# A change to a kernel

A Trainium2 kernel in raw Bass for eight cores. Each change is traced through the code before it is run; then its result is given, and at the end why.

## The inputs

From the reference program:

~~~python
D_MODEL = 1024
BATCH = 1
SEQ = 1024
DEPTH = 1
CHUNK = 64
Q_BLOCK = 128
EPS = 1e-6
A_HEADS = 8
A_HEAD_DIM = 64
A_Q_LORA = 256
A_KV_LORA = 256
IDX_HEADS = 8
IDX_DIM = 64
IDX_TOPK_MAX = 256
ATTN_SCALE = A_HEAD_DIM ** -0.5
IDX_SCALE = (IDX_HEADS * IDX_DIM) ** -0.5
B_HEADS = 4
B_HEAD_DIM = 128
B_QK = B_HEADS * B_HEAD_DIM
CONV_WIDTH = 4
REL_BUCKETS = 32
REL_MAX_DIST = 128
MEM_LEN = 256
X_HEADS = 4
X_HEAD_DIM = 128
P_HEADS = 8
N_KEYS = 128
N_EXPERTS = N_KEYS * N_KEYS
P_TOPK = 16
P_QDIM = 256
P_TOKEN_BLOCK = 128
COL_WIDTHS = (A_Q_LORA, A_KV_LORA, IDX_DIM, IDX_HEADS, B_QK, B_QK, B_QK, B_QK, B_HEADS, B_HEADS)
IN_COLS = sum(COL_WIDTHS)
MIX_WIDTH = A_HEADS * A_HEAD_DIM + B_HEADS * B_HEAD_DIM
kernel_name = 'hybrid_dsa_gdn_peer_block'
~~~

The reference program's inputs, by name, type and shape, before any split over the cores:

~~~text
x: float32 [1, 1024, 1024]
mem: float32 [1, 256, 1024]
g_mix: float32 [1, 1024]
w_in: float32 [1, 1024, 2640]
g_cq: float32 [1, 256]
g_ckv: float32 [1, 256]
g_kidx: float32 [1, 64]
w_uq: float32 [1, 256, 8, 64]
w_iq: float32 [1, 256, 8, 64]
w_uk: float32 [1, 256, 8, 64]
w_uv: float32 [1, 256, 8, 64]
rel_bias: float32 [32, 8]
conv_w: float32 [1, 4, 1536]
A_log: float32 [1, 4]
dt_bias: float32 [1, 4]
g_onorm: float32 [1, 128]
w_out: float32 [1, 1024, 1024]
g_cross: float32 [1, 1024]
g_mem: float32 [1, 1024]
wq_x: float32 [1, 1024, 4, 128]
wk_x: float32 [1, 1024, 4, 128]
wv_x: float32 [1, 1024, 4, 128]
wo_x: float32 [1, 4, 128, 1024]
g_ffn: float32 [1, 1024]
w_pq: float32 [1, 1024, 8, 256]
sub_keys: float32 [1, 8, 2, 128, 128]
u_emb: float32 [1, 16384, 1024]
v_emb: float32 [1, 16384, 1024]
g_final: float32 [1024]
~~~

## The kernel

This version passes the check below. Parts that the changes do not touch are left out, as marked.

~~~python
from contextlib import ExitStack, contextmanager
import math
import numpy as np
import concourse.bass as bass
from concourse import mybir
P = 128
CORES = 8
D_MODEL, SEQ = 1024, 1024
NT = SEQ // P
OWN = NT - 1
DK = D_MODEL // P
CHUNK = 64
EPS = 1e-6
A_HEADS, A_DIM, A_LORA = 8, 64, 256
IDX_HEADS, IDX_DIM, TOPK = 8, 64, 256
B_HEADS, B_DIM = 4, 128
B_QK = B_HEADS * B_DIM
CONV = 4
MEM, X_HEADS, X_DIM = 256, 4, 128
P_HEADS, N_KEYS, P_TOPK = 8, 128, 16
N_EXPERTS = N_KEYS * N_KEYS
REL_BUCKETS, REL_MAX_DIST = 32, 128
NEAR = 2 * P
NREL = 3 * P
COL_IDX = 2 * A_LORA
COL_QKV = COL_IDX + IDX_DIM + IDX_HEADS
COL_Z = COL_QKV + 3 * B_QK
COL_AB = COL_Z + B_QK
IN_COLS = COL_AB + 2 * B_HEADS
L_IDX = A_LORA
L_W = L_IDX + IDX_DIM
# ... lines 32 to 42 stand in the diff
INADMISSIBLE = -2e30
F32 = mybir.dt.float32
U32 = mybir.dt.uint32
F32R = mybir.dt.float32r
ALU = mybir.AluOpType
ACT = mybir.ActivationFunctionType
AX = mybir.AxisListType
# ... lines 50 to 55 left out
class Order:
    def __init__(self, eng, sem, base=0):
        self.eng, self.sem, self.base, self.n = eng, sem, base, 0
    def then(self, ins):
        self.n += 1
        ins.then_inc(self.sem, 1)
        self.eng.wait_ge(self.sem, self.base + self.n)
def bcast(ap, axis, n):
    shape = list(ap.shape)
    shape.insert(axis, n)
    return ap.unsqueeze(axis).to_broadcast(shape)
def wait(eng, sem, value):
    if not isinstance(value, int) or value > 0:
        eng.wait_ge(sem, value)
# ... lines 70 to 74 left out
        last = pe.matmul(out, lhsT=ll, rhs=rh, start=False, stop=(k == chunks - 1))
    return last
def inputs(nc, a, hT, hL, lat, cq, ssq, zs, xkT, xv, ident, loads):
# ... lines 78 to 84 left out
    with ExitStack() as ctx:
        sb = lambda n, sh, dt=F32: ctx.enter_context(nc.sbuf_tensor(n, sh, dt))
# ... lines 87 to 95 left out
        for at, p in ((3, 1), (6, 2), (9, 3)):
# ... lines 97 to 116 left out
        def memory_load(eng, j):
            if j >= 2:
                eng.wait_ge(s["kv_mm"], j - 1)
# ... lines 120 to 153 left out
        def _(pe):
            def turn(n):
                pe.wait_ge(s["scaled"], n + 1)
                if n >= 2:
                    if n - 2 < MT:
                        pe.wait_ge(s["turned"], n - 1)
                    else:
                        pe.wait_ge(s["lowed"], n - 1 - MT)
                for k in range(DK):
                    last = pe.transpose(pst[:, n % 2, k * P:(k + 1) * P], rows[:, n % NB, k * P:(k + 1) * P], ident)
                last.then_inc(s["transposed"], 1)
# ... lines 165 to 185 left out
        def _(act):
# ... lines 187 to 199 left out
            def turn(n):
                if n + 1 < N and n != MT - 1:
                    roots(n + 1)
                if n == MT + 1:
                    high(0)
                if n == N - 3:
                    high(1)
                act.wait_ge(s["transposed"], n + 1)
                out = memT[:, :, toks(n)] if n < MT else hT[:, :, toks(tiles[n - MT])]
                act.activation(out, pst[:, n % 2, :].rearrange("p (k n) -> p k n", k=DK), ACT.Copy).then_inc(s["turned"], 1)
                if n == MT - 1:
                    roots(n + 1)
# ... lines 212 to 290 left out
    at = COL_QKV + ("qkv".index(kind) * B_HEADS + h) * P
    return slice(at, at + P)
def project_delta(nc, a, hT, hL, wc, nat, qn, ident, score, top8, adm):
# ... lines 294 to 305 left out
    with ExitStack() as ctx:
        sb = lambda n, sh, dt=F32: ctx.enter_context(nc.sbuf_tensor(n, sh, dt))
        wch, wcl = sb("pj_wch", [P, 2, DK, P], F32R), sb("pj_wcl", [P, 2, DK, P], F32R)
        conv = sb("pj_conv", [P, 2, SEQ])
        square = sb("pj_square", [P, NT, P])
# ... lines 311 to 318 left out
        before = lambda c: sum(len(parts_of(i)) for i in range(c))
# ... lines 320 to 365 left out
        def _(act):
            def chunk_high(c):
                if c >= 2:
                    act.wait_ge(s[f"wc_loaded{c % 2}"], 16 * (c // 2))
                    act.wait_ge(s["chunk_done"], before(c - 1))
                act.activation(wch[:, c % 2], wc[:, c % 2], ACT.Copy).then_inc(s["wc_high"], 1)
            def token_major_out(c):
                src = pst[:, c % 2, :].rearrange("p (t n) -> p t n", t=NT)
                if normed[c]:
                    wait(act, s["squared"], normed_to(c) - 1)
                for i, part in enumerate(parts_of(c)):
                    act.wait_ge(s["nat_done"], before(c) + i + 1)
                    tiles = slice(part.start // P, part.stop // P)
                    if not normed[c]:
                        act.activation(nat[:, tiles, B_HEADS + chunks[c][1], :], src[:, tiles], ACT.Copy).then_inc(s["value_staged"], 1)
# ... lines 381 to 385 left out
            def last_tap(c, i):
                act.wait_ge(s["chunk_done"], before(c) + i + 1)
                if c >= 2:
                    act.wait_ge(s["nat_done"], before(c - 1))
                part = parts_of(c)[i]
                src = slice(QT - P, QT) if is_q[c] else part
                act.activation(conv[:, c % 2, part], psn[:, c % 2, src], ACT.Copy, scale=cw[:, place[c], CONV - 1:CONV]).then_inc(s["tap_done"], 1)
            def silu(c, i):
                act.wait_ge(s["conv_done"], before(c) + i + 1)
# ... lines 395 to 431 left out
        def _(dve):
            order = Order(dve, s["conv_step"])
            rounds = top_rounds(dve, order, score, top8, adm, range(ROUNDS_FIRST, ROUNDS_LAST))
            def fill(n):
                for _ in range(n):
                    next(rounds, None)
            def stage_out(c):
# ... lines 439 to 445 left out
                else:
                    dve.tensor_tensor(nat[:, :, chunks[c][1], :], src, bcast(rinv[:, r, :], 2, P), ALU.mult).then_inc(s["key_staged"], 1)
# ... lines 448 to 450 left out
            for c in range(CH):
                for i, part in enumerate(parts_of(c)):
                    fill(FILLS[c][i])
                    dve.wait_ge(s["tap_done"], before(c) + i + 1)
                    for tap in reversed(range(CONV - 1)):
# ... lines 456 to 458 left out
                        else:
                            first = max(part.start, back)
                            out, src = conv[:, c % 2, first:part.stop], psn[:, c % 2, first - back:part.stop - back]
                        ins = dve.scalar_tensor_tensor(out, src, cw[:, place[c], tap:tap + 1], out, ALU.mult, ALU.add)
                        if tap:
                            order.then(ins)
# ... lines 465 to 470 left out
            for turned in range(last_long(CH), CH):
                stage_out(turned)
            fill(TOPK)
def shape_constants():
    i = np.arange(P)
    same = (i[:, None] // CHUNK) == (i[None, :] // CHUNK)
    j_le_i = i[:, None] <= i[None, :]
# ... lines 478 to 484 stand in the diff
    large = exact + (np.log(np.maximum(n, exact).astype(np.float32) / np.float32(exact)) / np.float32(math.log(REL_MAX_DIST / exact)) * np.float32(half - exact)).astype(np.int32)
    bucket = np.where(rel > 0, half, 0) + np.where(n < exact, n, np.minimum(large, half - 1))
    b = np.arange(REL_BUCKETS)[:, None]
    relhot = (b == bucket[None, :]).astype(np.float32) - (b == half - 1).astype(np.float32)
    f = lambda z: np.ascontiguousarray(z).astype(np.float32)
# ... lines 490 to 499 stand in the diff
    m = np.zeros((P, SEQ), np.float32)
    m[:, :(CORES - 1 - core) * P] = INADMISSIBLE
    m[:CHUNK, SEQ - CHUNK:] = INADMISSIBLE
    return m
def prepare(nc, a, lat, cq, ssq, relb, gains, consts, tri, adm, keysT, qT, latT, score, top8, gatings, early):
    beta, g, eg, etail, dch, beg = gatings
    H, B = IDX_HEADS, B_HEADS
    with ExitStack() as ctx:
        sb = lambda n, sh, dt=F32: ctx.enter_context(nc.sbuf_tensor(n, sh, dt))
# ... lines 509 to 514 left out
        widx = sb("sp_widx", [P, H])
        dtb, alog = sb("sp_dtb", [P, B]), sb("sp_alog", [P, B])
        size, soft, gate, sums = sb("sp_size", [P, NT, B]), sb("sp_soft", [P, NT, B]), sb("sp_gate", [P, NT, B]), sb("sp_sums", [P, 4, NT, B])
# ... lines 518 to 548 left out
        def _(act):
            act.wait_ge(s["eps_ready"], 1)
            act.activation(root[:, 0:NT + 1], ssq[:, 0:NT + 1], ACT.Sqrt, bias=epst[:, 0:1], scale=1.0 / A_LORA)
            act.activation(root[:, NT + 1:], ssq[:, NT + 1:], ACT.Sqrt, bias=epst[:, 0:1], scale=1.0 / IDX_DIM).then_inc(s["rooted"], 1)
            for i, (src, tiles, gain, out) in enumerate(banks):
                act.wait_ge(s["transposed"], i + 1)
                act.activation(out, ps[:, i % USED, 0:len(tiles) * P], ACT.Copy, scale=gains[:, gain:gain + 1]).then_inc(s["lat_ready"], 1)
            def gates():
                act.activation(beta[:, :, :], lat[:, :, L_B:L_B + B], ACT.Sigmoid).then_inc(s["beta_ready"], 1)
                act.wait_ge(s["rows_loaded"], 32)
                act.activation(alog[:, :], alog[:, :], ACT.Exp).then_inc(s["alog_done"], 1)
# ... lines 560 to 562 left out
                act.activation(soft[:, :, :], size[:, :, :], ACT.Exp, scale=-1.0).then_inc(s["negexp_done"], 1)
# ... lines 564 to 571 left out
                act.activation(dch[:, :, :, :], sums[:, 2:4], ACT.Exp).then_inc(s["exps_done"], 1)
# ... lines 573 to 581 left out
            for i in range(index_from, nj):
                name, lhsT, rhs, width, out, scale, needs = jobs[i]
                act.wait_ge(s["proj_mm"], i + 1)
                act.activation(out, ps[:, 4 + (i - index_from) % 3, 0:width], ACT.Copy, scale=scale).then_inc(s["evac"], 1)
        @block.tensor
        def _(pe):
            pe.matmul(ps[0:A_HEADS, USED, 0:NREL], lhsT=relb[:, :], rhs=consts["relhot"], start=True, stop=True).then_inc(s["bias_mm"], 1)
# ... lines 589 to 595 left out
            def job(i):
                name, lhsT, rhs, width, out, scale, needs = jobs[i]
                pe.wait_ge(s[name], 16)
                bank = early_bank(i) if i < index_from else 4 + (i - index_from) % 3
                pe.wait_ge(s["lat_ready"], max(needs, bank + 1))
# ... lines 601 to 629 left out
        def _(dve):
# ... lines 631 to 640 left out
            for half in range(2):
                ts = slice(half * 4, half * 4 + 4)
                dve.tensor_tensor(lat[:, ts, 0:A_LORA], lat[:, ts, 0:A_LORA], bcast(rinv[:, ts], 2, A_LORA), ALU.mult).then_inc(s["normed"], 1)
# ... lines 644 to 646 left out
            dve.tensor_tensor(gate[:, :, :], lat[:, :, L_A:L_A + B], row(dtb), ALU.add).then_inc(s["dt_added"], 1)
# ... lines 648 to 651 left out
            def gates():
                dve.wait_ge(s["negexp_done"], 1)
                dve.tensor_scalar(soft[:, :, :], soft[:, :, :], 1.0, None, ALU.add).then_inc(s["plus_one_done"], 1)
# ... lines 655 to 657 left out
                dve.scalar_tensor_tensor(soft[:, :, :], gate[:, :, :], 0.0, soft[:, :, :], ALU.max, ALU.add).then_inc(s["soft_ready"], 1)
# ... lines 659 to 664 left out
                dve.tensor_copy(sums[:, :, :, :].rearrange("p a t h -> p (a t h)"), ps[:, USED, 0:4 * NT * B]).then_inc(s["sums_ready"], 1)
                dve.wait_ge(s["sums_ready"], 1)
                dve.tensor_copy(g[:, :, :], sums[:, 0])
                dve.tensor_tensor(etail[:, :, :], sums[:, 1], sums[:, 0], ALU.subtract).then_inc(s["tail_ready"], 1)
# ... lines 669 to 678 left out
            for h in range(H):
                dve.wait_ge(s["relu_done"], h + 1)
                dve.scalar_tensor_tensor(score, dots_[:, h % 3, :], widx[:, h:h + 1], score if h else adm, ALU.mult, ALU.add).then_inc(s["relu_used"], 1)
                dve.wait_ge(s["relu_used"], h + 1)
                next(steps, None)
            for _ in top_rounds(dve, order, score, top8, adm, range(ROUNDS_FIRST)):
                pass
def mixers(nc, a, heads, gatings, nat, qn, zs, score, top8, adm, mix, spare, consts, late):
# ... lines 687 to 712 stand in the diff
        psS = ps[:, 4:6, :].rearrange("p a n -> p (a n)")
        psO = ps[:, 7, :]
# ... lines 715 to 725 stand in the diff
            sp.dma_start(shifted.rearrange("p (h c) -> p h c", h=H), bass.AP(a["bias_rows"].tensor, 0, [[1, P], [NREL, H], [1, NEAR]])).then_inc(s["shifted_loaded"], 16)
            sp.dma_start(gon[:, :], a["g_onorm"].partition_broadcast(P)).then_inc(s["gon_loaded"], 16)
            keys_place, tile_places = late
            sp.wait_ge(s["k_mm"], NT)
            for t, (dst, src) in enumerate(tile_places):
                sp.wait_ge(s["side_ready"], t + 1)
                sp.dma_start(dst, src).then_inc(s["late"], 16)
            sp.wait_ge(s["dots_mm"], H)
# ... lines 734 to 736 left out
        def _(pe):
            def dots(h):
                if h >= 1:
                    pe.wait_ge(s["logit_done"], h)
                for c in range(0, SEQ, 512):
                    last = pe.matmul(psS[:, c:c + 512], lhsT=qT[rows_of(h), h // 2, :], rhs=keysT[rows_of(h), h // 2, c:c + 512], start=True, stop=True)
                last.then_inc(s["dots_mm"], 1)
            def each(out, lhsT, rhs):
                for h in range(B):
                    last = pe.matmul(out[:, h], lhsT=lhsT(h), rhs=rhs(h), start=True, stop=True)
                return last
            row_bank, kk_bank = (bank[5], bank[7]), (bank[6], bank[3])
            def k_transposed(t):
                for h in range(B):
                    last = pe.transpose(bank[4][:, h], nat[:, t, h, :], ident)
                last.then_inc(s["k_mm"], 1)
                wait(pe, s["dexp_ready"], t - 1)
                for h in range(B):
                    last = pe.matmul(row_bank[t % 2][:, h], lhsT=g[:, t, h:h + 1].to_broadcast([P, P]), rhs=ident, start=True, stop=True)
                last.then_inc(s["row_mm"], 1)
            k_transposed(0)
            for t in range(NT):
                pe.wait_ge(s["kT_ready"], t + 1)
                if t + 1 < NT:
                    k_transposed(t + 1)
                wait(pe, s["m_ready"], t - 1)
                each(kk_bank[t % 2], lambda h: kT_[:, t % 2, h, :], lambda h: kT_[:, t % 2, h, :]).then_inc(s["kk_mm"], 1)
# ... lines 764 to 766 left out
            pe.wait_ge(s["dexp_ready"], NT)
# ... lines 768 to 771 left out
            pe.wait_ge(s["m_ready"], NT)
            each(bank[6], lambda h: qT_[:, h, :], lambda h: kT_[:, OWN % 2, h, :]).then_inc(s["qk_mm"], 1)
            pe.wait_ge(s["shifted_loaded"], 16)
            for j in range(4):
                last = pe.matmul(ps[:, j, :], lhsT=consts["flip"], rhs=shifted[:, j * 512:(j + 1) * 512], start=True, stop=True)
            last.then_inc(s["bias_mm"], 1)
            pe.wait_ge(s["intra_ready"], 1)
            for h in range(B):
                last = pe.transpose(bank[4][:, h], intra[:, h, :], ident)
            last.then_inc(s["intraT_mm"], 1)
            def transpose_probs(n, half):
                pe.wait_ge(s["exp_done"], n + 1)
                wait(pe, s["prob_ready"], 2 * n + half)
                for j in range(HALF_T):
                    last = pe.transpose(bank[6][:, j], logit[n % 2][:, (half * HALF_T + j) * P:(half * HALF_T + j + 1) * P], ident)
                last.then_inc(s["prob_mm"], 1)
            def weigh_values(n):
                pe.wait_ge(s["prob_ready"], 2 * n + 2)
                if n == 0:
                    pe.wait_ge(s["v_ready"], NT)
# ... lines 792 to 818 stand in the diff
            def carry_v(t, c):
                r = slice(c * CHUNK, (c + 1) * CHUNK)
                pe.wait_ge(s["wT_ready"], t + 1)
                pe.wait_ge(s["state_ready"], 2 * t + c + 1)
                for h in range(B):
                    last = pe.matmul(bank[3][r, h], lhsT=wT[:, h, r], rhs=state[:, c, h, :], start=True, stop=True)
                last.then_inc(s["vp_mm"], 1)
            def carry_state(t, c):
                r = slice(c * CHUNK, (c + 1) * CHUNK)
                pe.wait_ge(s["vnew_ready"], 2 * t + c + 1)
                if t < OWN or c == 0:
                    for h in range(B):
                        last = pe.matmul(bank[3][:, h], lhsT=ktail[r, t % 2, h, :], rhs=vnew[r, h, :], start=True, stop=True)
                    last.then_inc(s["kv_mm"], 1)
# ... lines 833 to 885 stand in the diff
                act.wait_ge(s["k_mm"], t + 1)
                if t >= 2:
                    act.wait_ge(s["kk_mm"], t - 1)
                act.activation(kT_[:, t % 2], bank[4], ACT.Copy).then_inc(s["kT_ready"], 1)
                act.wait_ge(s["dexp_ready"], t + 1)
                act.activation(decay[:, t % 2], decay[:, t % 2], ACT.Exp).then_inc(s["decay_ready"], 1)
            act.wait_ge(s["q_mm"], 1)
            act.activation(qT_[:, :, :], bank[4], ACT.Copy)
            act.activation(qdT[:, :, :], bank[5], ACT.Copy).then_inc(s["qT_ready"], 1)
            act.wait_ge(s["bias_mm"], 1)
            act.activation(near[:, :, :].rearrange("p h c -> p (h c)"), ps[:, 0:4, :].rearrange("p a n -> p (a n)"), ACT.Copy).then_inc(s["near_ready"], 1)
            act.wait_ge(s["intraT_mm"], 1)
            act.activation(intraT[:, :, :], bank[4], ACT.Copy).then_inc(s["intraT_ready"], 1)
            for t in range(NT):
                act.wait_ge(s["v_mm"], t + 1)
                act.activation(v[:, t, :], ps[:, 6 + t % 2, :], ACT.Copy).then_inc(s["v_ready"], 1)
            def probs_out(n, half):
                act.wait_ge(s["prob_mm"], 2 * n + half + 1)
# ... lines 904 to 940 stand in the diff
                    pool.wait_ge(s["dexp_ready"], t - 1)
                pool.tensor_tensor(dmg[:, t % 2], bcast(dmask, 1, B), wide(g, t), ALU.add).then_inc(s["dmg_ready"], 1)
            def weighed(t):
                pool.wait_ge(s["decay_ready"], t + 1)
                if t >= 2:
                    pool.wait_ge(s["m_ready"], t - 1)
                pool.tensor_tensor(dstr[:, t % 2], decay[:, t % 2], wide(beta, t), ALU.mult).then_inc(s["dstr_ready"], 1)
# ... lines 948 to 953 left out
            def spread(t):
                e = t % 2
                if t >= 2:
                    pool.wait_ge(s["uw_mm"], t - 1)
                elif t == 0:
                    pool.wait_ge(s["bias_mm"], 1)
                mask = bcast(consts["submask"].rearrange("p (b j) -> p b j", b=NSUB), 1, B)
                for w in range(2):
                    own = subinv[:, w, :, t * B:(t + 1) * B].rearrange("p j h -> p h j")
                    last = pool.tensor_tensor(inv[:, e, w].rearrange("p h (b j) -> p h b j", b=NSUB), bcast(own, 2, NSUB), mask, ALU.mult)
                last.then_inc(s["inv_spread"], 1)
                pool.tensor_tensor(vb[:, e], nat[:, t, B:], wide(beta, t), ALU.mult)
                pool.tensor_tensor(kbg[:, e], nat[:, t, 0:B], wide(beg, t), ALU.mult)
# ... lines 967 to 978 stand in the diff
        @block.vector
        def _(dve):
            order = Order(dve, s["vorder"])
            def decay_logs(t):
                dve.wait_ge(s["dmg_ready"], t + 1)
                dve.wait_ge(s["row_mm"], t + 1)
                if t >= 2:
                    dve.wait_ge(s["dstr_ready"], t - 1)
                dve.tensor_tensor(decay[:, t % 2], dmg[:, t % 2], (bank[5], bank[7])[t % 2], ALU.subtract).then_inc(s["dexp_ready"], 1)
            rounds = top_rounds(dve, order, score, top8, adm, range(ROUNDS_LAST, TOPK // 8))
            def fill(n):
                for _ in range(n):
                    next(rounds, None)
            fill(3)
            decay_logs(0)
            for t in range(NT):
                if t + 1 < NT:
                    decay_logs(t + 1)
                fill(1 if t % HALF_T < HALF_T - 1 else 0)
# ... lines 998 to 1053 stand in the diff
                if h >= 2:
                    dve.wait_ge(s["prob_mm"], 2 * (h - 1))
                dve.tensor_tensor(logit[h % 2], psS, score, ALU.add).then_inc(s["logit_done"], 1)
            def largest(h):
                x = logit[h % 2]
# ... lines 1059 to 1089 stand in the diff
            dve.wait_ge(s["orinv_ready"], 1)
            dve.tensor_tensor(mix[:, W4:].rearrange("p (h n) -> p h n", n=P), o[:, :, :], bcast(orinv[:, :], 2, P), ALU.mult)
def inverse_root(pool, order, out, squares, power):
    order.then(pool.tensor_tensor(out, squares[:, 0:1], squares[:, 1:2], ALU.add))
    order.then(pool.tensor_scalar(out, out, 1.0 / D_MODEL, EPS, ALU.mult, ALU.add))
    order.then(pool.tensor_tensor(out, out, power, ALU.pow))
def cross_attention(nc, mix, x, w, ident, first, first_loaded, late, late_loaded, wq, wo, kT, v, gain_cross, gain_ffn, places, outT, squares_out):
    H, SCALE = X_HEADS, X_DIM ** -0.5
    HALF_K = DK // 2
    with ExitStack() as ctx:
        sb = lambda n, sh: ctx.enter_context(nc.sbuf_tensor(f"ca_{n}", sh, F32))
        xqT = sb("xqT", [P, H, P])
        oT = sb("oT", [P, H, P])
        mixT, xT = (places[0][:, i] for i in range(2))
        prob = places[1][:, 0, :].rearrange("p (h n) -> p h n", h=H)
        probT = places[1][:, 1, :].rearrange("p (h m n) -> p h m n", h=H, m=2)
        junk = places[2]
        largest, nmax, rsum, rinv = (sb(n, [P, H]) for n in ("largest", "nmax", "rsum", "rinv"))
# ... lines 1108 to 1116 left out
        def _(sp):
            sp.dma_start(*first).then_inc(first_loaded, 16)
# ... lines 1119 to 1121 left out
        def _(pe):
# ... lines 1123 to 1133 left out
            for half in range(2):
                for k in range(DK):
                    last = pe.matmul(ps[:, 2 + half, :], lhsT=mixT[:, k, :], rhs=half_of(w[:, k, :], half), start=(k == 0), stop=(k == DK - 1))
                last.then_inc(s["y_mm"], 1)
# ... lines 1138 to 1157 left out
            last.then_inc(s["o_mm"], 1)
            pe.wait_ge(s["oT_ready"], 1)
            pe.wait_ge(first_loaded, 16)
            for half in range(2):
                for h in range(H):
                    last = pe.matmul(ps[:, 2 + half, :], lhsT=oT[:, h, :], rhs=half_of(wo[:, h, :], half), start=(h == 0), stop=(h == H - 1))
                last.then_inc(s["y_mm"], 1)
            turn_x(1)
        @block.scalar
        def _(act):
            def squares(norm, sums):
                for half in range(2):
                    act.wait_ge(s["added"], 2 * norm + half + 1)
                    act.activation(junk[:, half, :], half_of(x, half), ACT.Square, accum_out=sums[:, half:half + 1]).then_inc(s["squared"], 1)
            act.wait_ge(s["mix_turned"], 1)
            act.activation(mixT[:, 0:HALF_K, :], by_k(ps[:, 0, :]), ACT.Copy).then_inc(s["mix_evac"], 1)
            squares(0, ssq)
            act.wait_ge(s["q_mm"], 1)
            act.activation(xqT[:, :, :], by_k(ps[:, 4, :]), ACT.Copy).then_inc(s["q_ready"], 1)
            act.wait_ge(s["max_ready"], 1)
            for h in range(H):
                act.activation(prob[:, h, :], psL[:, h, :], ACT.Exp, bias=nmax[:, h:h + 1], scale=scale[:, 0:1], accum_out=rsum[:, h:h + 1]).then_inc(s["exp_done"], 1)
            act.wait_ge(s["probT_mm"], 1)
            act.activation(probT[:, 0:2, :, :], psT[:, 0:2, :, :], ACT.Copy).then_inc(s["probT_ready"], 1)
            act.wait_ge(s["o_mm"], 1)
            act.activation(oT[:, :, :], by_k(ps[:, 7, :]), ACT.Copy).then_inc(s["oT_ready"], 1)
            squares(1, squares_out)
        @block.gpsimd
        def _(pool):
# ... lines 1187 to 1190 left out
            pool.tensor_scalar(scale[:, :], scale[:, :], SCALE, 0.0, ALU.mult, ALU.add).then_inc(s["scaled"], 1)
        @block.vector
        def _(dve):
# ... lines 1194 to 1196 left out
            def add(n):
                dve.wait_ge(s["y_mm"], n + 1)
                dve.tensor_tensor(half_of(x, n % 2), half_of(x, n % 2), ps[:, 2 + n % 2, :], ALU.add).then_inc(s["added"], 1)
# ... lines 1200 to 1211 left out
            dve.tensor_scalar(nmax[:, :], largest[:, :], scale[:, 0:1], None, ALU.mult).then_inc(s["max_ready"], 1)
# ... lines 1213 to 1223 left out
def experts(nc, a, x, hT, squares, gain_row, w_pq, keys, consts, final_gain, out, stored, late_loaded, late_count):
    H, K, W = P_HEADS, P_TOPK, 8
# ... lines 1226 to 1229 left out
    ident, iota = consts["ident"], consts["iota"]
    with ExitStack() as ctx:
        sb = lambda n, sh, dt=F32: ctx.enter_context(nc.sbuf_tensor(n, sh, dt))
# ... lines 1233 to 1304 left out
        def _(act):
            def route(h):
# ... lines 1307 to 1309 left out
                act.activation(qT[:, h % 2].rearrange("p i n -> p (i n)"), psq[:, h % 2, 0:2 * P], ACT.Copy).then_inc(s["q_ready"], 1)
# ... lines 1311 to 1313 left out
                act.activation(sc[:, h % 2].rearrange("p i n -> p (i n)"), pss[:, h % 2, 0:2 * P], ACT.Copy).then_inc(s["s_ready"], 1)
                yield
                act.wait_ge(s["expert_ready"], 2 * (h + 1) + 1)
                act.activation(gate[:, h, :], best[:, :], ACT.Exp, bias=nbest[:, :], scale=rinv_x, accum_out=gsum[:, h:h + 1]).then_inc(s["exp_done"], 1)
            def slot(n):
# ... lines 1319 to 1324 left out
                act.activation(weight[:, at], act_[:, at], ACT.Copy, scale=gate[:, n // K, n % K:n % K + 1]).then_inc(s["weighed"], 1)
                act.wait_ge(s["weighed"], n + 1)
                if n >= 2:
                    act.wait_ge(s["y_mm"], n - 1)
                act.activation(diag[:, n % 2, :], ident, ACT.Copy, scale=weight[:, at]).then_inc(s["diag_ready"], 1)
            by_heads(route, slot)
            for half in range(2):
                act.wait_ge(s["y_added"], half + 1)
                act.activation(half_of(junk[:, 0, :], half), half_of(x, half), ACT.Square, accum_out=ssq[:, half:half + 1]).then_inc(s["squared"], 1)
            act.wait_ge(s["gained"], 2)
            act.wait_ge(s["norm_step"], NORM_STEPS)
            act.activation(half_of(y, 1), half_of(y, 1), ACT.Copy, scale=rinv_y).then_inc(s["y_ready"], 1)
            act.wait_ge(s["y_ready"], 1)
            act.dma_start(half_of(out, 1), half_of(y, 1)).then_inc(stored, 16)
        @block.vector
        def _(dve):
            order = Order(dve, s["vorder"])
            def route(h):
                dve.wait_ge(s["s_ready"], h + 1)
                if h >= 1:
                    dve.wait_ge(s["exp_done"], h)
# ... lines 1346 to 1388 left out
                dve.wait_ge(s["exp_done"], h + 1)
# ... lines 1390 to 1394 left out
            def slot(n):
# ... lines 1396 to 1398 left out
                dve.scalar_tensor_tensor(junk[:, n % 2, :], rows[:, n % NB, 0:D_MODEL], 1.0, hrow[:, :], ALU.mult, ALU.mult, accum_out=dot[:, n:n + 1]).then_inc(s["dots_done"], 1)
            by_heads(route, slot)
            for half in range(2):
                dve.wait_ge(s["y_half"], half + 1)
                dve.tensor_tensor(half_of(x, half), half_of(x, half), psY[:, half, :], ALU.add).then_inc(s["y_added"], 1)
            for half in range(2):
                dve.wait_ge(s["y_added"], half + 1)
                dve.tensor_tensor(half_of(y, half), half_of(x, half), half_of(final_gain, half), ALU.mult).then_inc(s["gained"], 1)
            dve.wait_ge(s["gained"], 1)
            dve.wait_ge(s["norm_step"], NORM_STEPS)
            dve.tensor_scalar(half_of(y, 0), half_of(y, 0), rinv_y, None, ALU.mult).then_inc(s["scaled"], 1)
        @block.sync
        def _(sp):
# ... lines 1412 to 1418 stand in the diff
    by_k = lambda n: a[n].rearrange("(k p) c -> p k c", p=P)
    stored, wo_loaded, late_loaded = (nc.alloc_semaphore(n) for n in ("output_stored", "wo_loaded", "late_loaded"))
    with ExitStack() as ctx:
        def sb(stack, name, shape, dt=F32, side="left"):
            return stack.enter_context(nc.sbuf_tensor(name, shape, dt, side=side))
        small = {n: sb(ctx, f"c_{n}", list(a[f"c_{n}"].shape)) for n in CONSTANTS}
        small |= {n: sb(ctx, f"s_{n}", [P, w]) for n, w in GAINS.items()}
        stream, xkT, xv = sb(ctx, "stream", [P, 1, D_MODEL]), sb(ctx, "xkT", [P, X_HEADS, MEM]), sb(ctx, "xv", [P, MEM // P, 512])
        consts = {n: whole(t) for n, t in small.items()}
        ident = consts["ident"]
        with ExitStack() as front:
            zs = sb(front, "zs", [P, B_QK])
            gatings = [sb(front, n, [P, NT, B_HEADS]) for n in ("beta", "g", "eg", "etail")] + [sb(front, "dch", [P, 2, NT, B_HEADS]), sb(front, "beg", [P, NT, B_HEADS])]
            with ExitStack() as normed:
                hT, hL = sb(normed, "mixT", [P, DK, SEQ], F32R, "right"), sb(normed, "mixL", [P, DK, SEQ], F32R, "right")
                with ExitStack() as latents:
# ... lines 1435 to 1443 left out
                    with nc.sbuf_tensor("c_tri", [P, 4, P], F32) as tri:
# ... lines 1445 to 1462 left out
def kernel(**inputs):
# ... lines 1464 to 1467 left out
    shared = {
        "mem": g["mem"][0], "w_in": g["w_in"][0],
        "g_mix_row": g["g_mix"][0], "g_cross": column(g["g_cross"][0]), "g_mem_row": g["g_mem"][0], "g_ffn": column(g["g_ffn"][0]), "g_ffn_row": g["g_ffn"][0],
        "g_lat": np.stack([*g["g_cq"][0].reshape(2, P), *g["g_ckv"][0].reshape(2, P), np.tile(g["g_kidx"][0], 2)], 1),
# ... lines 1472 to 1496 left out
~~~

## The check

Each version is built for the chip and then run in the instruction-level simulator with its race detector on. The run must end, and the outputs must be finite and agree with the reference within bounds. A version can fail by a data race, a semaphore race, a deadlock, NaN or inf, wrong values, a read of memory that it has not written, or a refusal by the build. The simulator fills memory that was never written with NaN and refuses most reads of bytes that still belong to an earlier tile.

## Change 1, to the kernel above

~~~diff
--- before.py
+++ after.py
@@ -32,11 +32,10 @@
 L_A = L_W + IDX_HEADS
 L_B = L_A + B_HEADS
 N_LAT = L_B + B_HEADS
-SUB = 16
+SUB = 32
 NSUB = P // SUB
 HALF_T = NT // 2
-SQUARE = 2 * SUB
-assert SQUARE == NT * B_HEADS == 32
+assert SUB == NT * B_HEADS and 2 * SUB == CHUNK
 ROUNDS_FIRST, ROUNDS_LAST = 4, 25
 MASKED = -1e30
 TAKEN = -3e38
@@ -478,7 +477,6 @@
     even = np.repeat((i < CHUNK)[:, None], P, 1)
     tri = np.stack([same & j_le_i, same, even, ~even], 1)
     lower = same & (i[:, None] >= i[None, :])
-    lev = [(i[:, None] // (2 * b) == i[None, :] // (2 * b)) & (i[:, None] // b % 2 == 1) & (i[None, :] // b % 2 == 0) for b in (SUB, 2 * SUB)]
     rel = np.arange(NREL) - (NEAR - 1)
     half, exact = REL_BUCKETS // 2, REL_BUCKETS // 4
     n = np.abs(rel)
@@ -490,10 +488,7 @@
     return {
         "ident": f(np.eye(P)), "flip": f(np.eye(P)[::-1]), "tri": f(tri),
         "dmask": f(np.where(lower, 0, MASKED)),
-        "levT": f(np.stack([z.T for z in lev], 1)),
-        "first": f((i % SQUARE < SUB)[:, None]),
         "submask": f(i[:, None] // SUB == i[None, :] // SUB),
-        "subeye": f(np.broadcast_to(np.eye(SUB).reshape(1, -1), (P, SUB * SUB))),
         "relhot": f(relhot), "iota": f(np.broadcast_to(i[None, :], (P, P))),
     }
 def admissible(core):
@@ -687,26 +682,24 @@
     H, B, W4 = A_HEADS, B_HEADS, B_HEADS * P
     keysT, qT, latT, w_uv, v = heads
     beta, g, eg, etail, dch, beg = gatings
-    ident, dmask, levT = (consts[n] for n in ("ident", "dmask", "levT"))
+    ident, dmask = (consts[n] for n in ("ident", "dmask"))
     with ExitStack() as ctx:
         sb = lambda n, sh, dt=F32: ctx.enter_context(nc.sbuf_tensor(n, sh, dt))
-        subinv, near = sb("mx_subinv", [P, 2, SUB, SQUARE]), sb("mx_near", [P, H, NEAR])
+        subinv, near = sb("mx_subinv", [P, 2, SUB, SUB]), sb("mx_near", [P, H, NEAR])
         nmax, rsum, ainv = sb("mx_nmax", [P, H]), sb("mx_rsum", [P, H]), sb("mx_ainv", [P, H])
         m, rows = sb("mx_m", [P, NT, B, P]), sb("mx_rows", [P, 2, 2, B, P])
         dmg = rows[:, 1]
         probT = rows[:, :, :, :, :].rearrange("p a b h n -> p a (b h) n")
         decay, dstr, kT_, ktail, kbg = (sb(f"mx_{n}", [P, 2, B, P]) for n in ("decay", "dstr", "kT", "ktail", "kbg"))
         vb = kT_
-        blocks, sub = sb("mx_blocks", [P, SUB, SQUARE]), sb("mx_sub", [P, SUB, 2, SUB])
-        subT, subtmp = sb("mx_subT", [P, 2, SUB, 2, SUB]), sb("mx_subtmp", [P, SUB, 2, SUB])
+        sub, subT, subtmp = sb("mx_sub", [P, SUB, SUB]), sb("mx_subT", [P, 2, SUB, SUB]), sb("mx_subtmp", [P, SUB * SUB // 4])
         inv = spare.rearrange("p e (w h) n -> p e w h n", w=2)
-        cT = sb("mx_cT", [P, 2, B, P])
-        logit = [z[:, :, :, :].rearrange("p e h n -> p (e h n)") for z in (decay, dstr)]
+        logit = [two[:, :, :, :].rearrange("p e h n -> p (e h n)") for two in (decay, dstr)]
         shifted = spare.rearrange("p e k n -> p (e k n)")
-        y, u, wT, vnew = (sb(f"mx_{n}", [P, B, P]) for n in ("y", "u", "wT", "vnew"))
+        z, u, wT, vnew = (sb(f"mx_{n}", [P, B, P]) for n in ("z", "u", "wT", "vnew"))
         state = sb("mx_state", [P, 2, B, P])
         qd, qT_, qdT = (sb(f"mx_{n}", [P, B, P]) for n in ("qd", "qT_", "qdT"))
-        intra, intraT, o = y, qT_, qd
+        intra, intraT, o = z, qT_, qd
         square, gon = sb("mx_square", [P, P]), sb("mx_gon", [P, P])
         oss, orinv, power = sb("mx_oss", [P, B]), sb("mx_orinv", [P, B]), sb("mx_power", [P, B])
         ps = ctx.enter_context(nc.psum_tensor("mx_ps", [P, 8, 512], F32))
@@ -715,11 +708,11 @@
         bank = [ps[:, i, :].rearrange("p (h n) -> p h n", h=B) for i in range(8)]
         s = ctx.enter_context(phase(nc, "mix",
             "gon_loaded shifted_loaded bias_mm near_ready late vorder porder v_mm v_ready dots_mm logit_done max_ready exp_done prob_mm prob_ready out_mm "
-            "k_mm kT_ready dmg_ready row_mm dexp_ready decay_ready dstr_ready kk_mm m_ready blocks_ready eye_ready sub_ready subinv_ready subinv_turned "
+            "k_mm kT_ready dmg_ready row_mm dexp_ready decay_ready dstr_ready kk_mm m_ready eye_ready sub_ready lower_ready subinv_ready subinv_turned "
             "inv_spread side_ready qd_ready q_mm qT_ready qk_mm intra_ready intraT_mm intraT_ready "
-            "mT_mm c_ready y_mm y_ready x_mm inv_merged invT_merged uw_mm wT_ready u_ready vp_mm vnew_ready kv_mm state_decayed state_ready o_mm oss_ready orinv_ready zg_ready"))
+            "z_mm z_ready x_mm invT_merged uw_mm wT_ready u_ready vp_mm vnew_ready kv_mm state_ready o_mm oss_ready orinv_ready zg_ready"))
         block = ctx.enter_context(nc.Block())
-        wide = lambda z, t: bcast(z[:, t, :], 2, P)
+        wide = lambda each, t: bcast(each[:, t, :], 2, P)
         rows_of = lambda h: slice(h % 2 * A_DIM, (h % 2 + 1) * A_DIM)
         @block.sync
         def _(sp):
@@ -792,27 +785,15 @@
                 for j in range(NT):
                     last = pe.matmul(psO[:, n * A_DIM:(n + 1) * A_DIM], lhsT=probT[:, n % 2, j, :], rhs=v[:, j, n * A_DIM:(n + 1) * A_DIM], start=(j == 0), stop=(j == NT - 1))
                 last.then_inc(s["out_mm"], 1)
-            def turn(t):
-                for h in range(B):
-                    last = pe.transpose(bank[0][:, h], m[:, t, h, :], ident)
-                last.then_inc(s["mT_mm"], 1)
-            def merge_y(t, level):
-                if level == 0:
-                    pe.wait_ge(s["c_ready"], t + 1)
-                    pe.wait_ge(s["inv_spread"], t + 1)
-                else:
-                    pe.wait_ge(s["inv_merged"], t + 1)
-                each(bank[0], lambda h: cT[:, level, h, :], lambda h: inv[:, t % 2, 0, h, :]).then_inc(s["y_mm"], 1)
-            def merge_x(t, level):
-                pe.wait_ge(s["y_ready"], 2 * t + level + 1)
+            def merge_z(t):
+                pe.wait_ge(s["inv_spread"], t + 1)
+                each(bank[0], lambda h: m[:, t, h, :], lambda h: inv[:, t % 2, 1, h, :]).then_inc(s["z_mm"], 1)
+            def merge_x(t):
+                pe.wait_ge(s["z_ready"], t + 1)
                 wait(pe, s["u_ready"], t)
-                wait(pe, s["invT_merged"], 2 * t + level)
-                last = each(bank[2], lambda h: y[:, h, :], lambda h: inv[:, t % 2, 1, h, :])
-                if level == 0:
-                    last = each(bank[1], lambda h: inv[:, t % 2, 1, h, :], lambda h: y[:, h, :])
-                last.then_inc(s["x_mm"], 1)
+                each(bank[2], lambda h: inv[:, t % 2, 0, h, :], lambda h: z[:, h, :]).then_inc(s["x_mm"], 1)
             def chunk_uw(t):
-                pe.wait_ge(s["invT_merged"], 2 * t + 2)
+                pe.wait_ge(s["invT_merged"], t + 1)
                 pe.wait_ge(s["side_ready"], t + 1)
                 each(bank[1], lambda h: kbg[:, t % 2, h, :], lambda h: inv[:, t % 2, 1, h, :])
                 each(bank[2], lambda h: inv[:, t % 2, 1, h, :], lambda h: vb[:, t % 2, h, :]).then_inc(s["uw_mm"], 1)
@@ -833,53 +814,47 @@
             def own_outputs(c):
                 r = slice(c * CHUNK, (c + 1) * CHUNK)
                 pe.wait_ge(s["vnew_ready"], 2 * OWN + c + 1)
-                pe.wait_ge(s["logit_done"], H)
                 for h in range(B):
-                    pe.matmul(bank[4][r, h], lhsT=qdT[:, h, r], rhs=state[:, c, h, :], start=True, stop=False)
-                    last = pe.matmul(bank[4][r, h], lhsT=intraT[r, h, r], rhs=vnew[r, h, :], start=False, stop=True)
+                    pe.matmul(bank[0][r, h], lhsT=qdT[:, h, r], rhs=state[:, c, h, :], start=True, stop=False)
+                    last = pe.matmul(bank[0][r, h], lhsT=intraT[r, h, r], rhs=vnew[r, h, :], start=False, stop=True)
                 last.then_inc(s["o_mm"], 1)
             for t in range(NT):
                 if t >= 2:
                     pe.wait_ge(s["v_ready"], t - 1)
-                if t == 2:
-                    pe.wait_ge(s["near_ready"], 1)
-                    turn(0)
                 for k in range(2):
                     last = pe.matmul(ps[:, 6 + t % 2, :], lhsT=latT[:, k, t * P:(t + 1) * P], rhs=w_uv[:, k, :], start=(k == 0), stop=(k == 1))
                 last.then_inc(s["v_mm"], 1)
             pe.wait_ge(s["intraT_ready"], 1)
-            dots(0)
-            for t in range(NT + 1):
-                here, before = t < NT, t >= 1
+            pe.wait_ge(s["near_ready"], 1)
+            pe.wait_ge(s["lower_ready"], NSUB)
+            for t in range(NT + 2):
+                here, before, new, old = t < NT, 1 <= t <= NT, 1 <= t <= H, t >= 2
                 if here:
-                    merge_y(t, 0)
+                    merge_z(t)
                 if before:
                     carry_v(t - 1, 0)
+                if new:
+                    dots(t - 1)
                 if here:
-                    if before:
-                        dots(t)
-                    merge_x(t, 0)
+                    merge_x(t)
                 if before:
                     carry_state(t - 1, 0)
-                    transpose_probs(t - 1, 0)
-                if here:
-                    merge_y(t, 1)
+                if old:
+                    transpose_probs(t - 2, 0)
                 if before:
                     carry_v(t - 1, 1)
                     if t == NT:
                         own_outputs(0)
-                    transpose_probs(t - 1, 1)
+                if old:
+                    transpose_probs(t - 2, 1)
                 if here:
-                    merge_x(t, 1)
+                    chunk_uw(t)
                 if before:
                     carry_state(t - 1, 1)
                     if t == NT:
                         own_outputs(1)
-                    weigh_values(t - 1)
-                if t + 1 < NT:
-                    turn(t + 1)
-                if here:
-                    chunk_uw(t)
+                if old:
+                    weigh_values(t - 2)
         @block.scalar
         def _(act):
             for t in range(NT):
@@ -904,37 +879,36 @@
                 if n >= 2:
                     act.wait_ge(s["out_mm"], n - 1)
                 act.activation(probT[:, n % 2, half * HALF_T:(half + 1) * HALF_T, :], bank[6], ACT.Copy).then_inc(s["prob_ready"], 1)
-            def y_out(t, l):
-                act.wait_ge(s["y_mm"], 2 * t + l + 1)
-                act.activation(y[:, :, :], bank[0], ACT.Copy).then_inc(s["y_ready"], 1)
-            for t in range(NT + 1):
+            def own_squares():
+                act.wait_ge(s["o_mm"], 2)
+                for h in range(B):
+                    if h >= 1:
+                        act.wait_ge(s["oss_ready"], h)
+                    act.activation(square[:, :], bank[0][:, h], ACT.Square, accum_out=oss[:, h:h + 1]).then_inc(s["oss_ready"], 1)
+            for t in range(NT + 2):
                 if t < NT:
-                    y_out(t, 0)
-                if t >= 1:
-                    probs_out(t - 1, 0)
+                    act.wait_ge(s["z_mm"], t + 1)
+                    act.activation(z[:, :, :], bank[0], ACT.Copy).then_inc(s["z_ready"], 1)
+                if t == NT + 1:
+                    own_squares()
+                if t >= 2:
+                    probs_out(t - 2, 0)
+                    probs_out(t - 2, 1)
                 if t < NT:
-                    y_out(t, 1)
-                if t >= 1:
-                    probs_out(t - 1, 1)
-                if t < NT:
-                    act.wait_ge(s["max_ready"], t + 1)
-                    act.activation(logit[t % 2], logit[t % 2], ACT.Exp, bias=nmax[:, t:t + 1], accum_out=rsum[:, t:t + 1]).then_inc(s["exp_done"], 1)
                     act.wait_ge(s["uw_mm"], t + 1)
                     act.activation(wT[:, :, :], bank[1], ACT.Copy).then_inc(s["wT_ready"], 1)
+                    wait(act, s["vnew_ready"], 2 * t)
                     act.activation(u[:, :, :], bank[2], ACT.Copy).then_inc(s["u_ready"], 1)
-            act.wait_ge(s["o_mm"], 2)
-            for h in range(B):
-                if h >= 1:
-                    act.wait_ge(s["oss_ready"], h)
-                act.activation(square[:, :], bank[4][:, h], ACT.Square, accum_out=oss[:, h:h + 1]).then_inc(s["oss_ready"], 1)
+                if 1 <= t <= H:
+                    act.wait_ge(s["max_ready"], t)
+                    act.activation(logit[(t - 1) % 2], logit[(t - 1) % 2], ACT.Exp, bias=nmax[:, t - 1:t], accum_out=rsum[:, t - 1:t]).then_inc(s["exp_done"], 1)
         @block.gpsimd
         def _(pool):
             order = Order(pool, s["porder"])
             pool.memset(power[:, :], -0.5)
-            eye = consts["subeye"].rearrange("p (i j) -> p i j", i=SUB)
-            for b in range(2):
-                last = pool.tensor_copy(subT[:, 0, :, b], eye)
-            last.then_inc(s["eye_ready"], 1)
+            eye = subT[:, 0].rearrange("p j i -> p (j i)")
+            order.then(pool.memset(eye, 0.0))
+            pool.memset(eye[:, 0:SUB * SUB:SUB + 1], 1.0).then_inc(s["eye_ready"], 1)
             pool.tensor_tensor(qd[:, :, :], qn[:, :, :], wide(eg, OWN), ALU.mult).then_inc(s["qd_ready"], 1)
             def decays(t):
                 if t >= 2:
@@ -967,12 +941,16 @@
                 if t >= 2:
                     pool.wait_ge(s["kv_mm"], 2 * (t - 1))
                 pool.tensor_tensor(ktail[:, e], nat[:, t, 0:B], wide(etail, t), ALU.mult).then_inc(s["side_ready"], 1)
+            pool.wait_ge(s["sub_ready"], NSUB)
+            for r in range(0, P, SUB):
+                pool.memset(m[r:r + SUB, :, :, r:r + SUB].rearrange("p t h j -> p (t h) j"), 0.0).then_inc(s["lower_ready"], 1)
+            pool.wait_ge(s["lower_ready"], NSUB)
             pool.wait_ge(s["subinv_turned"], 1)
             for t in range(NT):
                 spread(t)
             pool.wait_ge(s["gon_loaded"], 16)
-            z = zs.rearrange("p (h n) -> p h n", h=B)
-            pool.tensor_tensor(z, z, bcast(gon[:, :], 1, B), ALU.mult).then_inc(s["zg_ready"], 1)
+            zg = zs.rearrange("p (h n) -> p h n", h=B)
+            pool.tensor_tensor(zg, zg, bcast(gon[:, :], 1, B), ALU.mult).then_inc(s["zg_ready"], 1)
             pool.wait_ge(s["oss_ready"], B)
             order.then(pool.tensor_scalar(orinv[:, :], oss[:, :], 1.0 / B_DIM, EPS, ALU.mult, ALU.add))
             pool.tensor_tensor(orinv[:, :], orinv[:, :], power[:, :], ALU.pow).then_inc(s["orinv_ready"], 1)
@@ -998,56 +976,41 @@
                 dve.wait_ge(s["dstr_ready"], t + 1)
                 dve.wait_ge(s["kk_mm"], t + 1)
                 dve.tensor_tensor(m[:, t], (bank[6], bank[3])[t % 2], dstr[:, t % 2], ALU.mult).then_inc(s["m_ready"], 1)
-                if t % HALF_T == HALF_T - 1:
-                    dve.wait_ge(s["m_ready"], t + 1)
-                    half = slice((t + 1 - HALF_T) * B, (t + 1) * B)
-                    for r in range(0, P, SQUARE):
-                        rows_ = slice(r, r + SQUARE)
-                        pair = [m[rows_, t + 1 - HALF_T:t + 1, :, c:c + SUB].rearrange("p t h j -> p (t h) j") for c in (r, r + SUB)]
-                        dve.scalar_tensor_tensor(blocks[rows_, :, half].rearrange("p j n -> p n j"), pair[0], consts["first"][rows_, :], pair[1], ALU.mult, ALU.add).then_inc(s["blocks_ready"], 1)
-            dve.wait_ge(s["blocks_ready"], 2 * (P // SQUARE))
-            dve.transpose(sub[:, :, :, :].rearrange("p j s i -> p (j s i)"), blocks[:, :, :].rearrange("p j n -> p (j n)")).then_inc(s["sub_ready"], 1)
+            dve.wait_ge(s["m_ready"], NT)
+            for r in range(0, P, SUB):
+                square_of = m[r:r + SUB, :, :, r:r + SUB].rearrange("p t h j -> p j (t h)")
+                dve.transpose(sub[r:r + SUB], square_of).then_inc(s["sub_ready"], 1)
             dve.memset(state[:, 0], 0.0).then_inc(s["state_ready"], 1)
             dve.wait_ge(s["qk_mm"], 1)
             dve.tensor_tensor(intra[:, :, :], bank[6], decay[:, OWN % 2], ALU.mult).then_inc(s["intra_ready"], 1)
             dve.wait_ge(s["intra_ready"], 1)
-            dve.wait_ge(s["sub_ready"], 1)
+            dve.wait_ge(s["sub_ready"], NSUB)
             dve.wait_ge(s["eye_ready"], 1)
             T = subT[:, 0]
             for j in range(SUB - 1):
-                tmp = subtmp[:, 0:j + 1, :, j + 1:]
-                order.then(dve.tensor_tensor(tmp, bcast(sub[:, j, :, j + 1:], 1, j + 1), bcast(T[:, 0:j + 1, :, j], 3, SUB - 1 - j), ALU.mult))
-                order.then(dve.tensor_tensor(T[:, 0:j + 1, :, j + 1:], T[:, 0:j + 1, :, j + 1:], tmp, ALU.subtract))
-            dve.tensor_copy(subT[:, 1], T.rearrange("p j s i -> p i s j")).then_inc(s["subinv_ready"], 1)
+                done, rest = j + 1, SUB - 1 - j
+                tmp = subtmp[:, 0:done * rest].rearrange("p (a i) -> p a i", a=done)
+                order.then(dve.tensor_tensor(tmp, bcast(sub[:, j, j + 1:], 1, done), bcast(T[:, 0:done, j], 2, rest), ALU.mult))
+                order.then(dve.tensor_tensor(T[:, 0:done, j + 1:], T[:, 0:done, j + 1:], tmp, ALU.subtract))
+            dve.tensor_copy(subT[:, 1], T.rearrange("p j i -> p i j")).then_inc(s["subinv_ready"], 1)
             dve.wait_ge(s["subinv_ready"], 1)
             for w in range(2):
-                last = dve.transpose(subinv[:, w].rearrange("p j n -> p (j n)"), subT[:, w].rearrange("p j s i -> p (j s i)"))
+                last = dve.transpose(subinv[:, w].rearrange("p j n -> p (j n)"), subT[:, w].rearrange("p j i -> p (j i)"))
             last.then_inc(s["subinv_turned"], 1)
-            def between(t):
-                dve.wait_ge(s["mT_mm"], t + 1)
-                for level in range(2):
-                    last = dve.tensor_tensor(cT[:, level], bank[0], bcast(levT[:, level, :], 1, B), ALU.mult)
-                last.then_inc(s["c_ready"], 1)
-            def merge(t, level):
-                e = t % 2
-                dve.wait_ge(s["x_mm"], 2 * t + level + 1)
-                if level == 0:
-                    dve.tensor_tensor(inv[:, e, 0], inv[:, e, 0], bank[1], ALU.subtract).then_inc(s["inv_merged"], 1)
-                else:
-                    dve.wait_ge(s["invT_merged"], 2 * t + 1)
-                dve.tensor_tensor(inv[:, e, 1], inv[:, e, 1], bank[2], ALU.subtract).then_inc(s["invT_merged"], 1)
+            def merge(t):
+                dve.wait_ge(s["x_mm"], t + 1)
+                dve.tensor_tensor(inv[:, t % 2, 1], inv[:, t % 2, 1], bank[2], ALU.subtract).then_inc(s["invT_merged"], 1)
             def carry_v(t, c):
                 r = slice(c * CHUNK, (c + 1) * CHUNK)
                 dve.wait_ge(s["vp_mm"], 2 * t + c + 1)
                 dve.wait_ge(s["u_ready"], t + 1)
                 dve.tensor_tensor(vnew[r, :, :], u[r, :, :], bank[3][r], ALU.subtract).then_inc(s["vnew_ready"], 1)
-                if t < OWN or c == 0:
-                    dve.tensor_tensor(state[:, 1 - c], state[:, c], bcast(dch[:, c, t, :], 2, P), ALU.mult).then_inc(s["state_decayed"], 1)
             def carry_state(t, c):
                 if t < OWN or c == 0:
-                    dve.wait_ge(s["state_decayed"], 2 * t + c + 1)
                     dve.wait_ge(s["kv_mm"], 2 * t + c + 1)
-                    dve.tensor_tensor(state[:, 1 - c], state[:, 1 - c], bank[3], ALU.add).then_inc(s["state_ready"], 1)
+                    for h in range(B):
+                        last = dve.scalar_tensor_tensor(state[:, 1 - c, h], state[:, c, h], dch[:, c, t, h:h + 1], bank[3][:, h], ALU.mult, ALU.add)
+                    last.then_inc(s["state_ready"], 1)
                     dve.wait_ge(s["state_ready"], 2 * t + c + 2)
             def logits(h):
                 dve.wait_ge(s["dots_mm"], h + 1)
@@ -1059,31 +1022,25 @@
                 dve.wait_ge(s["logit_done"], h + 1)
                 order.then(dve.tensor_tensor(x[:, SEQ - NEAR:], x[:, SEQ - NEAR:], near[:, h, :], ALU.add))
                 dve.tensor_reduce(nmax[:, h:h + 1], x, AX.X, ALU.max, negate=True).then_inc(s["max_ready"], 1)
-            between(0)
-            fill(TOPK)
             dve.wait_ge(s["near_ready"], 1)
             for t in range(NT + 1):
                 here, before = t < NT, t >= 1
                 if before:
                     carry_v(t - 1, 0)
-                if here:
-                    logits(t)
-                    merge(t, 0)
-                if before:
+                    fill(TOPK)
+                    logits(t - 1)
                     carry_state(t - 1, 0)
                 if here:
-                    largest(t)
+                    merge(t)
                 if before:
                     carry_v(t - 1, 1)
-                if here:
-                    merge(t, 1)
-                if before:
+                    largest(t - 1)
                     carry_state(t - 1, 1)
-                if t + 1 < NT:
-                    between(t + 1)
+                else:
+                    fill(4)
             dve.wait_ge(s["zg_ready"], 1)
             dve.wait_ge(s["oss_ready"], B)
-            order.then(dve.tensor_tensor(o[:, :, :], bank[4], zs.rearrange("p (h n) -> p h n", h=B), ALU.mult))
+            order.then(dve.tensor_tensor(o[:, :, :], bank[0], zs.rearrange("p (h n) -> p h n", h=B), ALU.mult))
             dve.wait_ge(s["out_mm"], H)
             order.then(dve.reciprocal(ainv[:, :], rsum[:, :]))
             dve.tensor_tensor(mix[:, 0:W4].rearrange("p (h d) -> p h d", h=H), psO.rearrange("p (h d) -> p h d", h=H), bcast(ainv[:, :], 2, A_DIM), ALU.mult)
@@ -1412,7 +1369,7 @@
             sp.wait_ge(s["scaled"], 1)
             sp.dma_start(half_of(out, 0), half_of(y, 0)).then_inc(stored, 16)
             sp.wait_ge(stored, 32)
-CONSTANTS = ("ident", "flip", "relhot", "iota", "dmask", "levT", "submask", "subeye", "first")
+CONSTANTS = ("ident", "flip", "relhot", "iota", "dmask", "submask")
 GAINS = {"g_cross": DK, "g_ffn": DK, "g_lat": 5}
 def hybrid_block(nc, a, out):
     whole = lambda t: t[tuple(slice(None) for _ in t.shape)]
~~~

### Trace

1. The diff in order.
 - Constants: `SUB` 16→32, `NSUB` 8→4, `SQUARE` dropped. Host constants `levT`, `first`, `subeye` go.
 - Mixer buffers: `subinv` [P,2,32,32], `sub` [P,32,32], `subT` [P,2,32,32], `subtmp` [P,256]; `blocks` and `cT` go; `y` becomes `z`.
 - Semaphores: `lower_ready`, `z_mm`, `z_ready` come; `blocks_ready`, `mT_mm`, `c_ready`, `y_mm`, `y_ready`, `inv_merged`, `state_decayed` go.
 - PE: one merge level (`merge_z` bank 0, `merge_x` bank 2); own outputs move from bank 4 to bank 0; probabilities lag by one more trip, over NT+2 trips.
 - ACT: matching loop, `u` gated on `vnew_ready`, `own_squares` at trip 9.
 - Pool: identity by two memsets; diagonal blocks of `m` zeroed.
 - DVE: transposes straight from `m`, 31 substitution steps, fused state update, later `fill`.

2. Do the new shapes fit? NT·B = 32 = SUB and 2·32 = CHUNK, so the assert holds. `subtmp` needs (j+1)(31−j), at most 16·16 = 256 at j=15, exactly its width. The identity slice 0:1024:33 hits 0, 33, …, 1023, 32 places. `order.then` waits for the zero fill before the ones go in, and DVE waits `eye_ready` before using them.

3. Is `dve.transpose(sub[r:r+SUB], square_of)` right? The input is [32, j=32, (t h)=32]; t steps 512 and h steps 128, so (t h) merges at step 128. Each j is one 32×32 block, giving sub[r+n, j, i] = m[r+i, n, r+j]. Input and output start in the same quadrant. The Trainium skill says the DVE transpose works in 32×32 blocks, which this matches; it does not say that a strided three-dimensional operand is refused. That operand form remains a small risk.

4. Does substitution give the inverse? At step j, T[c,i] −= sub[j,i]·T[c,j] for i>j, c≤j, from identity: T[c,i] = X[i,c]. The diagonal of `m` is never read, since i>j. Transposed back, `subinv[:,0]` has X with row on the partition, and `subinv[:,1]` has its transpose. `spread` places them block-diagonally with b=4, j=32, matching the [P,128] mask.

5. Is one merge enough, and are its operands the right way round? With diagonal blocks zeroed, `m` holds only C, the lower block of each chunk: `dmask` removes the upper and cross-chunk entries through Exp. PE takes lhsT transposed: z = mᵀXᵀ = (XC)ᵀ; then lhsT = `inv[...,0]` = X gives XᵀCᵀXᵀ. The lower inverse block is −XCX, whose transpose is exactly that, subtracted from `inv[:, e, 1]`. `chunk_uw` reads only index 1, so index 0 needs no update. The values agree.

6. Could zeroing `m` overtake a reader? Pool waits `sub_ready` ≥ 4, which DVE raises once per quadrant transpose. PE waits `lower_ready` ≥ 4 before `merge_z(0)`. DVE itself waits `sub_ready` 4 before reading `sub`. `m` is complete beforehand through `m_ready` NT. Each count is reached once, by one engine.

7. Bank 0. Its first use was the bias; PE waits `near_ready`. `merge_z(t+1)` follows `merge_x(t)`, which waited `z_ready` t+1, so ACT has read the bank. `own_outputs(0)` at t=8 follows `merge_x(7)`, which waited `z_ready` 8. ACT reads after `o_mm` 2 and DVE only after `oss_ready` 4. Two readers never overlap. The dropped `logit_done` wait belonged to bank 4, no longer used there.

8. Banks 1 and 2. `merge_x(t)` waits `u_ready` t, `chunk_uw(t)` waits `invT_merged` t+1, and `carry_v(t-1,0)` has waited `wT_ready` t before bank 1 is rewritten. The removed level-0 write to bank 1 took its wait with it without leaving another user. Bank 3: `carry_state` waits `vnew_ready`; the next `carry_v` waits `state_ready`, raised by the last of four DVE reads. Strict FIFO on VectorE carries the earlier three.

9. SBUF reuse. ACT overwrites `z` at t after `z_mm` t+1, issued behind `merge_x(t-1)`; the skill states that matmuls complete in program order. `u(t)` waits `vnew_ready` 2t, the second half of chunk pair t−1, so DVE has read the old `u`. `wT(t)` follows `chunk_uw(t)`, itself after `carry_v(t-1,1)`. `spread(t)` waits `uw_mm` t−1 before reusing `inv[e]`, later than the DVE subtraction.

10. State counts. The memset gives 1, then fifteen updates give 16. `carry_v(7,1)` on PE waits 16, and DVE's last wait is 2·7+0+2 = 16. `state[:,1-c]` was last read by PE before the current `kv_mm`. One input is PSUM and one SBUF, so the one-PSUM-input rule is kept.

11. Can the loops lock?
 - t=0: PE merge_z, ACT copy, PE merge_x, DVE merge, PE uw, ACT wT and u; each link precedes its waiter.
 - t=1: dots(0) needs no logit; DVE finishes `fill(TOPK)` before reading `score`; `largest(0)` feeds ACT's exp after u(1).
 - t=4: `transpose_probs(2,0)` needs `exp_done` 3 from ACT trip 3. `transpose_probs(2,1)` needs `prob_ready` 5, raised in ACT trip 4 before its `uw_mm` wait. DVE `logits(3)` needs `prob_mm` 4, reached in PE trip 3.
 - t=8: `own_outputs(1)` needs vnew 16, from DVE after `logits(7)`, whose dots(7) PE has issued.
 - t=9: ACT has `o_mm` 2 before `probs_out(7,·)`, and PE only then transposes head 7.
 No cycle appears.

12. Space: the changed buffers go from 18,432 to 21,504 bytes per partition, while about 2,052 bytes of constants leave, so growth is about 1 KiB. The total cannot be formed from the printed lines. Renames: `zg`, `two` and `each` avoid capturing the new `z`. Removed names have no printed user left; the unprinted lines cannot be checked.

13. Weighing: algebra, counts and bank ownership close. The riskiest new access is `merge_z` reading Pool-zeroed `m`, closed by `pe.wait_ge(s["lower_ready"], NSUB)`. What remains is acceptance of the strided transpose and about 1 KiB of space. The forecast is a pass.

Verdict before the run: it passes the check (chance of passing: 82 in 100).

### Result

The version passed the check. It also gave the right result on a Trainium2 chip.

## Why change 1 passed

A near version failed with a data race:

~~~text
RaceCondition: Serialization hazard (Pool instruction with Q7 core 0 writing SBUF partitions 32-47 then Pool instruction with Q7 core 2 writing SBUF partitions 32-47): the earlier instruction is Pool instruction #61 and engine Pool is only synchronized with Pool instructions through #59 when the current instruction issues; two Q7 cores both reading, or both writing, the same 16 SBUF partitions at the same time can corrupt data and hang the Pool engine (seen on trn2 hardware). Make the Pool engine wait for the earlier instruction's completion before it issues the current one.
Earlier instruction:
[cut]
~~~

From that version to this one:

~~~diff
--- before.py
+++ after.py
@@ -827,5 +827,5 @@
             pe.wait_ge(s["intraT_ready"], 1)
             pe.wait_ge(s["near_ready"], 1)
-            pe.wait_ge(s["lower_ready"], 1)
+            pe.wait_ge(s["lower_ready"], NSUB)
             for t in range(NT + 2):
                 here, before, new, old = t < NT, 1 <= t <= NT, 1 <= t <= H, t >= 2
@@ -898,4 +898,5 @@
                     act.wait_ge(s["uw_mm"], t + 1)
                     act.activation(wT[:, :, :], bank[1], ACT.Copy).then_inc(s["wT_ready"], 1)
+                    wait(act, s["vnew_ready"], 2 * t)
                     act.activation(u[:, :, :], bank[2], ACT.Copy).then_inc(s["u_ready"], 1)
                 if 1 <= t <= H:
@@ -943,6 +944,6 @@
             pool.wait_ge(s["sub_ready"], NSUB)
             for r in range(0, P, SUB):
-                last = pool.memset(m[r:r + SUB, :, :, r:r + SUB].rearrange("p t h j -> p (t h) j"), 0.0)
-            last.then_inc(s["lower_ready"], 1)
+                pool.memset(m[r:r + SUB, :, :, r:r + SUB].rearrange("p t h j -> p (t h) j"), 0.0).then_inc(s["lower_ready"], 1)
+            pool.wait_ge(s["lower_ready"], NSUB)
             pool.wait_ge(s["subinv_turned"], 1)
             for t in range(NT):
~~~

The easiest place to break is the Pool engine's clearing of the diagonal blocks of `m`. Four memsets start at partitions 0, 32, 64 and 96. In a Pool compute instruction the Q7 cores count from the operand's start partition, so partitions 32-47 belong to core 2 in an instruction starting at 0 and to core 0 in the memset starting at 32.

The near version gave only the last memset an increment and put no Pool wait for their completion behind the four; the wait on `subinv_turned` that follows is for VectorE, which does not wait for them. Its message reports core 0 writing 32-47 in Pool instruction #61, then core 2 writing 32-47, with Pool synchronized only through #59. The earlier instruction is likely the memset at r=32 and the later one likely a full-width multiply in `spread`; the message cuts off the instructions.

Here each memset carries `.then_inc(s["lower_ready"], 1)` and Pool itself runs `pool.wait_ge(s["lower_ready"], NSUB)` before `spread`. The memsets among themselves cover disjoint partitions. PE's wait for `NSUB` follows the new count. The rule comes from the message; the GPSIMD page likewise says consecutive Pool instructions are no barrier between cores.

The near diff also adds `wait(act, s["vnew_ready"], 2 * t)`, which orders ACT's rewrite of `u` behind DVE's read; the message does not concern it.

The trace in hindsight. Step 6 came nearest: it counted `lower_ready` to 4 for PE, but never asked about Pool against Pool, so the wait that mattered most went unnamed. Step 13 accordingly named PE's wait as closing the riskiest access; the near run failed on Pool's own missing wait.

Step 11's count for `logits(3)` holds: `2 * (h - 1)` with h=3 is 4, and `transpose_probs(1, 1)` raises `prob_mm` to 4 in PE trip 3.

Step 9's closing of `u` is right. The result settles the strided transpose of step 3 and the space of step 12. Steps 12 and 13 rested partly on lines left out.

To carry over. When a change adds Pool instructions that start at other partitions than their Pool neighbours, check that Pool itself waits for their completion before the next instruction on those partitions; a wait on another engine alone does not cover this.
